# A change to a kernel

A Trainium2 kernel in Tile for eight cores. Each change is traced through the code before it is run; then its result is given, and at the end why.

## The inputs

From the reference program:

~~~python
D_MODEL = 1024
BATCH = 1
SEQ = 256
DEPTH = 2
N_A_LAYERS = max(1, DEPTH // 2)
N_B_LAYERS = DEPTH - N_A_LAYERS
D_RNN = D_MODEL
N_RG_BLOCKS = 8
RG_BW = D_RNN // N_RG_BLOCKS
CONV_WIDTH = 4
RG_C = 8.0
N_HEADS = 8
HEAD_DIM = 128
D_ATTN = N_HEADS * HEAD_DIM
MOBA_BLOCK = 256
MOBA_TOPK = 3
Q_CHUNK = 64
ROPE_THETA = 10000.0
EPS = 1e-6
NEG_INF = -1e30
kernel_name = "hawk_moba_yoco_hybrid"
_drawn_inputs = setup_float32
def setup_float32(seed: int = 0) -> dict:
    key = jax.random.key(0)
    ks = jax.random.split(key, 24)
    f32 = jnp.float32
    nA, nB = N_A_LAYERS, N_B_LAYERS
    def nrm(k, shape, scale):
        return jax.random.normal(k, shape, f32) * scale
    x = jax.random.normal(ks[0], (BATCH, SEQ, D_MODEL), f32)
    a_norm = 1.0 + nrm(ks[1], (nA, D_MODEL), 0.02)
    a_in_w = nrm(ks[2], (nA, D_MODEL, 2 * D_RNN), D_MODEL ** -0.5)
    a_conv_w = nrm(ks[3], (nA, CONV_WIDTH, D_RNN), CONV_WIDTH ** -0.5)
    a_conv_b = nrm(ks[4], (nA, D_RNN), 0.02)
    a_r_w = nrm(ks[5], (nA, N_RG_BLOCKS, RG_BW, RG_BW), RG_BW ** -0.5)
    a_r_b = nrm(ks[6], (nA, D_RNN), 0.02)
    a_i_w = nrm(ks[7], (nA, N_RG_BLOCKS, RG_BW, RG_BW), RG_BW ** -0.5)
    a_i_b = nrm(ks[8], (nA, D_RNN), 0.02)
    a_c = jax.random.uniform(ks[9], (nA, D_RNN), f32, 0.9, 0.999)
    a_base = a_c ** (1.0 / RG_C)
    a_lambda = jnp.log(a_base) - jnp.log1p(-a_base)
    a_out_w = nrm(ks[10], (nA, D_RNN, D_MODEL), D_RNN ** -0.5)
    kv_norm = 1.0 + nrm(ks[11], (D_MODEL,), 0.02)
    kv_w = nrm(ks[12], (D_MODEL, 2 * D_ATTN), D_MODEL ** -0.5)
    k_norm = 1.0 + nrm(ks[13], (HEAD_DIM,), 0.02)
    b_norm = 1.0 + nrm(ks[14], (nB, D_MODEL), 0.02)
    b_in_w = nrm(ks[15], (nB, D_MODEL, 2 * D_ATTN), D_MODEL ** -0.5)
    q_norm = 1.0 + nrm(ks[16], (nB, HEAD_DIM), 0.02)
    b_out_w = nrm(ks[17], (nB, D_ATTN, D_MODEL), D_ATTN ** -0.5)
    return {"x": x, "a_norm": a_norm, "a_in_w": a_in_w, "a_conv_w": a_conv_w, "a_conv_b": a_conv_b,
            "a_r_w": a_r_w, "a_r_b": a_r_b, "a_i_w": a_i_w, "a_i_b": a_i_b, "a_lambda": a_lambda,
            "a_out_w": a_out_w, "kv_norm": kv_norm, "kv_w": kv_w, "k_norm": k_norm,
            "b_norm": b_norm, "b_in_w": b_in_w, "q_norm": q_norm, "b_out_w": b_out_w}
def setup_float32(seed=0):
    import zlib
    import numpy as np
    out = dict(_drawn_inputs(seed))
    spreads = {}
    factors = {'a_norm': 6.02,
     'a_r_b': 8.0,
     'a_i_b': 8.0,
     'kv_norm': 8.0,
     'k_norm': 8.0,
     'b_norm': 8.0,
     'q_norm': 8.0}
    for name, (base, spread) in spreads.items():
        noise = np.random.default_rng([zlib.crc32(name.encode()), seed]).standard_normal(out[name].shape)
        drawn = base * np.exp(spread * noise) if base else spread * noise
        out[name] = __import__('jax').numpy.asarray(drawn.astype(out[name].dtype))
    for name, factor in factors.items():
        out[name] = (out[name] * factor).astype(out[name].dtype)
    return out
def setup_inputs():
    return {k: jnp.asarray(v).astype(jnp.bfloat16) for k, v in setup_float32(0).items()}
~~~

## The kernel

This version passes the check below.

~~~python
import math
import numpy as np
import concourse.bass as bass
from concourse import mybir
BF = mybir.dt.bfloat16
HF = mybir.dt.float16
F32 = mybir.dt.float32
AF = mybir.ActivationFunctionType
ALU = mybir.AluOpType
P = 128
EPS = 1e-6
NEG = -1e30
RG_C = 8.0
SYNC = mybir.DependencyInfo(mybir.DependencyClass.Sync, mybir.DependencyReason.DATA)
def input_shard_spec():
    c = ("core_a", "core_b", "hbm")
    return {
        "a_conv_w": (None, None, c),
        "a_conv_b": (None, c),
        "a_r_w": (None, c, None, None),
        "a_r_b": (None, c),
        "a_i_w": (None, c, None, None),
        "a_i_b": (None, c),
        "a_lambda": (None, c),
        "a_out_w": (None, None, c),
        "b_out_w": (None, None, c),
    }
def rope_table():
    half = 64
    inv = 10000.0 ** (-np.arange(half, dtype=np.float32) / np.float32(half))
    ang = inv[:, None].astype(np.float32) * np.arange(256, dtype=np.float32)[None, :]
    ang = np.concatenate([ang, ang], axis=0)
    return np.stack([np.cos(ang), np.sin(ang)], axis=1).astype(np.float32)
def kernel(tc, ins, outs):
    nc = tc.nc
    tab_d = nc.inline_tensor(rope_table(), name="rope_tab")
    with tc.tile_pool(name="sb", bufs=1) as sb, tc.tile_pool(
        name="ps", bufs=1, space=bass.MemoryType.PSUM
    ) as pp:
        with tc.manual_schedule():
            body(tc, nc, ins, outs[0], tab_d, sb, pp)
def body(tc, nc, ins, out, tab_d, sb, pp):
    def ps(bank, shape, dt=F32):
        return pp.tile(shape, dt, name="ps_" + bank, tag=bank)
    def st(shape, dt, name):
        return sb.tile(shape, dt, name=name)
    V, S, G, PE, SY = nc.vector, nc.scalar, nc.gpsimd, nc.tensor, nc.sync
    x = ins["x"]
    y = [st([P, P], HF, f"y{t}") for t in range(2)]
    yg = [st([P, 8, P], HF, f"yg{t}") for t in range(2)]
    x2b = [st([P, P], HF, f"x2b{t}") for t in range(2)]
    x2g = [st([P, 8, P], HF, f"x2g{t}") for t in range(2)]
    og = [st([P, P], HF, f"og{t}") for t in range(2)]
    ogg = [st([P, 8, P], HF, f"ogg{t}") for t in range(2)]
    ob = [st([P, P], BF, f"ob{t}") for t in range(2)]
    obg = [st([P, 8, P], BF, f"obg{t}") for t in range(2)]
    bufs = yg + x2g + ogg + obg
    xt = [st([P, 1024], BF, f"x{t}") for t in range(2)]
    wA = st([P, 2, 8, P], BF, "wA")
    prmA = st([8, P], BF, "prmA")
    prmB = st([8, P], BF, "prmB")
    prmC = st([18, P], BF, "prmC")
    rw = st([P, 2, P], BF, "rw")
    xc = st([P, 2, P], BF, "xc")
    wAo = st([P, 8, P], BF, "wAo")
    wBo = st([P, 8, P], BF, "wBo")
    W4r = st([P, 4, 8, P], BF, "W4r")
    W4 = st([P, 4, 8, P], HF, "W4")
    tab = st([P, 2, 256], F32, "tab")
    wa_src = ins["a_in_w"][0].rearrange("(k p) n -> p k n", p=P)
    kv_src = ins["kv_w"].rearrange("(k p) n -> p k n", p=P)
    b_src = ins["b_in_w"][0].rearrange("(k p) n -> p k n", p=P)
    ident = st([P, P], BF, "ident")
    mask = st([P, P], BF, "mask")
    rot = st([P, P], BF, "rot")
    idh = st([P, P], HF, "idh")
    ones = st([P, P], BF, "ones")
    onef = st([P, 1], F32, "onef")
    mhalf = st([P, 2], F32, "mhalf")
    epsb = st([P, 1], F32, "epsb")
    xbn = st([P, 4 + 256], HF, "xbn")
    wrm = st([P, 512], BF, "wrm")
    with tc.collective(
        replica_groups=[list(range(8))], shared_outs=[b[:] for b in bufs], sems=8
    ) as cc:
        def gather(i, dst, src):
            inc = cc.remote_dma_broadcast_einops(
                dst[:], src[:], remote_sem=cc.sems[i], repeat="R p f -> S p R f"
            )
            cc.wait_inc(cc.sems[i], inc, acquire=[dst[:]])
        SY.dma_start(xt[0][:], x[0, 0:P, :])
        S.preload_act_table_set("softplus")
        S.dma_start(prmA[:], ins["a_norm"][0].rearrange("(k p) -> k p", p=P))
        SY.dma_start(xt[1][:], x[0, P : 2 * P, :])
        SY.dma_start(prmB[0:4], ins["a_conv_w"][0])
        acol = S.partition_id() * P
        S.dma_start(wA[:, 0], wa_src[:, :, bass.ds(acol, P)])
        SY.dma_start(rw[:, 0], ins["a_r_w"][0, 0])
        SY.dma_start(rw[:, 1], ins["a_i_w"][0, 0])
        S.dma_start(wA[:, 1], wa_src[:, :, bass.ds(acol + 1024, P)])
        col = SY.partition_id() * P
        SY.dma_start(wAo[:], ins["a_out_w"][0].rearrange("(k p) n -> p k n", p=P))
        SY.dma_start(W4r[:, 0], kv_src[:, :, bass.ds(col, P)])
        SY.dma_start(W4r[:, 1], b_src[:, :, bass.ds(col, P)])
        SY.dma_start(xc[:], x[0].rearrange("(t p) d -> p t d", p=P)[:, :, bass.ds(col, P)])
        SY.dma_start(tab[:], tab_d[:, :, :])
        SY.dma_start(W4r[:, 2, 0:4], b_src[:, 0:4, bass.ds(col + 1024, P)])
        V.memset(ones[:], 1.0)
        V.memset(wrm[:], 0.0)
        V.memset(onef[:], 1.0)
        V.memset(mhalf[:], -0.5)
        V.memset(epsb[:], EPS)
        V.memset(xbn[:, 0:4], 0.0)
        G.memset(ident[:], 0.0)
        G.affine_select(
            ident[:], ident[:], pattern=[[-1, P]], base=0, channel_multiplier=1,
            compare_op=ALU.not_equal, fill=1.0,
        )
        for row, nm in ((4, "a_lambda"), (5, "a_r_b"), (6, "a_i_b"), (7, "a_conv_b")):
            G.dma_start(prmB[row : row + 1], ins[nm][:, :])
        wps = ps("h", [P, 512])
        def warm(n, w=512):
            for _ in range(n):
                PE.matmul(wps[:, 0:w], ones[:], wrm[:, 0:w], start=True, stop=True)
        warm(5)
        V.tensor_copy(idh[:], ident[:])
        an = st([P, 8], BF, "an")
        anf = st([P, 8], F32, "anf")
        xT = [st([P, 8, P], HF, f"xT{t}") for t in range(2)]
        ss = st([P, 2], F32, "ss")
        rs = st([P, 2], F32, "rs")
        dg = st([P, 2, P], HF, "dg")
        junk = st([P, 1024], BF, "junk")
        xp = [[ps("bcde"[2 * t + h], [P, 4, P], BF) for h in range(2)] for t in range(2)]
        for k in range(8):
            PE.transpose(xp[0][k // 4][:, k % 4], xt[0][:, k * P : (k + 1) * P], ident[:])
            if k == 1:
                anp = ps("a", [P, 8], BF)
                PE.transpose(anp[:], prmA[:], ident[0:8, 0:8])
        for k in range(8):
            PE.transpose(xp[1][k // 4][:, k % 4], xt[1][:, k * P : (k + 1) * P], ident[:])
        warm(2, 256)
        def evac(t, h):
            ks = slice(4 * h, 4 * h + 4)
            V.tensor_tensor(
                xT[t][:, ks], xp[t][h][:], an[:, ks].unsqueeze(2).to_broadcast([P, 4, P]), ALU.mult
            )
        def rstd(t):
            tt = slice(t, t + 1)
            V.tensor_scalar(ss[:, tt], ss[:, tt], 1.0 / 1024, EPS, ALU.mult, ALU.add)
            G.tensor_tensor(rs[:, tt], ss[:, tt], mhalf[:, tt], ALU.pow)
        V.tensor_copy(an[:], anp[:])
        V.tensor_copy(anf[:], anp[:])
        evac(0, 0)
        evac(0, 1)
        for t in range(2):
            S.activation(junk[:], xt[t][:], AF.Square, accum_out=ss[:, t : t + 1])
        rstd(0)
        evac(1, 0)
        rstd(1)
        V.tensor_scalar(dg[:, 0], ident[:], rs[:, 0:1], None, ALU.mult)
        V.tensor_tensor(
            xT[1][:, 4:6], xp[1][1][:, 0:2], an[:, 4:6].unsqueeze(2).to_broadcast([P, 2, P]), ALU.mult
        )
        for k in (6, 7):
            S.activation(xT[1][:, k], xp[1][1][:, k - 4], AF.Copy, scale=anf[:, k : k + 1])
        prB = ps("a", [P, 8], BF)
        prb = st([P, 8], F32, "prb")
        prh = st([P, 8], BF, "prh")
        rbc_ps = ps("f", [P, 2, P])
        xb_ps = ps("g", [P, 2, P])
        for k in range(8):
            PE.matmul(xb_ps[:, 0], wA[:, 0, k], xT[0][:, k], start=k == 0, stop=k == 7)
        PE.transpose(prB[:], prmB[:], ident[0:8, 0:8])
        PE.matmul(rbc_ps[:, 0], ones[:], dg[:, 0], start=True, stop=True)
        for k in range(8):
            PE.matmul(xb_ps[:, 1], wA[:, 0, k], xT[1][:, k], start=k == 0, stop=k == 7)
        V.tensor_copy(prh[:], prB[:])
        V.tensor_scalar(dg[:, 1], ident[:], rs[:, 1:2], None, ALU.mult)
        PE.matmul(rbc_ps[:, 1], ones[:], dg[:, 1], start=True, stop=True)
        V.tensor_copy(prb[:], prB[:])
        rwk = st([P, 3, 4, P], HF, "rwk")
        for k in range(4):
            V.tensor_scalar(rwk[:, 0, k], rw[:, 0], prb[:, k : k + 1], None, ALU.mult)
        rbc = st([P, 2, P], F32, "rbc")
        sp = st([P, 1], F32, "sp")
        S.copy(rbc[:], rbc_ps[:])
        S.activation(sp[:], prb[:, 4:5], AF.Softplus, scale=-1.0)
        S.preload_act_table_set("exp_and_others")
        V.tensor_tensor(
            xbn[:, 4:260].rearrange("p (t f) -> p t f", t=2), xb_ps[:], rbc[:], ALU.mult
        )
        for k in range(4):
            G.tensor_scalar(rwk[:, 2, k], ident[:], prb[:, k : k + 1], None, ALU.mult)
        ri_ps = ps("b", [P, 2, 256])
        gb_ps = ps("a", [P, 2])
        for g in range(2):
            PE.matmul(gb_ps[:, g : g + 1], rw[:, g], prh[:, 7:8], start=True, stop=True)
        for k in range(4):
            PE.matmul(ri_ps[:, 0], rwk[:, 0, k], xbn[:, 1 + k : 257 + k], start=k == 0, stop=k == 3)
        gb = st([P, 2], F32, "gb")
        sp4 = st([P, 1], F32, "sp4")
        V.tensor_tensor(gb[:], gb_ps[:], prb[:, 5:7], ALU.add)
        V.tensor_scalar(gb[:], gb[:], 0.5, None, ALU.mult)
        V.tensor_scalar(sp4[:], sp[:], RG_C / 2, None, ALU.mult)
        for k in range(4):
            V.tensor_scalar(rwk[:, 1, k], rw[:, 1], prb[:, k : k + 1], None, ALU.mult)
        ii_ps = ps("c", [P, 256])
        for k in range(4):
            PE.matmul(ii_ps[:], rwk[:, 1, k], xbn[:, 1 + k : 257 + k], start=k == 0, stop=k == 3)
        g_ps = ps("d", [P, 2, P])
        cv_ps = ps("e", [P, 256])
        for t in range(2):
            for k in range(8):
                PE.matmul(g_ps[:, t], wA[:, 1, k], xT[t][:, k], start=k == 0, stop=k == 7)
        for k in range(4):
            PE.matmul(cv_ps[:], rwk[:, 2, k], xbn[:, 1 + k : 257 + k], start=k == 0, stop=k == 3)
        for row, nm in ((0, "kv_norm"), (8, "b_norm")):
            src = ins[nm][:] if nm == "kv_norm" else ins[nm][0]
            G.dma_start(prmC[row : row + 8], src.rearrange("(k p) -> k p", p=P))
        G.dma_start(prmC[16:17], ins["k_norm"][:].unsqueeze(0))
        G.dma_start(prmC[17:18], ins["q_norm"][:, :])
        gn = st([P, 2, P], F32, "gn")
        tr = st([P, 256], F32, "tr")
        u = st([P, 256], F32, "u")
        a = st([P, 256], F32, "a")
        tl = st([P, 256], F32, "tl")
        w = st([P, 256], F32, "w")
        ti = st([P, 256], F32, "ti")
        tg = st([P, 2, P], F32, "tg")
        bt = st([P, 256], F32, "bt")
        hs = st([P, 256], F32, "hs")
        S.activation(tr[:], ri_ps[:, 0], AF.Tanh, bias=gb[:, 0:1], scale=0.5)
        V.tensor_scalar(u[:], tr[:], 1.0, sp4[:], ALU.add, ALU.mult)
        S.activation(ti[:], ii_ps[:], AF.Tanh, bias=gb[:, 1:2], scale=0.5)
        S.activation(a[:], u[:], AF.Exp, scale=-1.0)
        S.activation(tl[:], u[:], AF.Tanh)
        V.tensor_tensor(gn[:], g_ps[:], rbc[:], ALU.mult)
        S.activation(tg[:], gn[:], AF.Tanh, scale=0.5)
        S.preload_act_table_set("sqrt_and_others")
        V.tensor_tensor(w[:], a[:], a[:], ALU.mult)
        V.scalar_tensor_tensor(w[:], w[:], 1.0, tl[:], ALU.add, ALU.mult)
        for t in range(2):
            tt = slice(t * P, (t + 1) * P)
            S.activation(w[:, tt], w[:, tt], AF.Sqrt, scale=1.0 / 16)
        S.preload_act_table_set("natural_log_exp_and_others")
        V.tensor_scalar(bt[:], cv_ps[:], prb[:, 7:8], None, ALU.add)
        V.scalar_tensor_tensor(bt[:], ti[:], 1.0, bt[:], ALU.add, ALU.mult)
        V.scalar_tensor_tensor(gn[:], tg[:], 1.0, gn[:], ALU.add, ALU.mult)
        warm(12)
        prC = ps("a", [P, 18], BF)
        PE.transpose(prC[:], prmC[:], ident[0:18, 0:18])
        prc = st([P, 18], F32, "prc")
        V.tensor_copy(prc[:], prC[:])
        V.tensor_scalar(prc[:, 17:18], prc[:, 17:18], 1.0 / math.sqrt(P), None, ALU.mult)
        x2p = [ps("eg"[t], [P, P]) for t in range(2)]
        for t in range(2):
            PE.matmul(x2p[t][:], xc[:, t], ident[:], start=True, stop=False)
        warm(6)
        for t in range(2):
            tt = slice(t * P, (t + 1) * P)
            V.tensor_tensor(bt[:, tt], bt[:, tt], w[:, tt], ALU.mult)
            V.tensor_tensor_scan(
                hs[:, tt], a[:, tt], bt[:, tt],
                0.0 if t == 0 else hs[:, t * P - 1 : t * P], ALU.mult, ALU.add,
            )
            yi = V.tensor_tensor(y[t][:], hs[:, tt], gn[:, t], ALU.mult)
            gather(t, yg[t], y[t])
        d = SY.dma_start(W4r[:, 2, 4:8], b_src[:, 4:8, bass.ds(col + 1024, P)])
        tc.add_manual_dep(d.ins, yi.ins.name, SYNC, reason="send first")
        G.memset(mask[:], 0.0)
        G.affine_select(
            mask[:], mask[:], pattern=[[-1, P]], base=0, channel_multiplier=1,
            compare_op=ALU.is_ge, fill=NEG,
        )
        G.memset(rot[:], 0.0)
        G.affine_select(
            rot[:], rot[:], pattern=[[-1, P]], base=-64, channel_multiplier=1,
            compare_op=ALU.not_equal, fill=-1.0,
        )
        G.affine_select(
            rot[:], rot[:], pattern=[[-1, P]], base=64, channel_multiplier=1,
            compare_op=ALU.not_equal, fill=1.0,
        )
        def foldv(z, k, c0):
            V.tensor_scalar(W4[:, z, k], W4r[:, z, k], prc[:, c0 + k : c0 + k + 1], None, ALU.mult)
        def folds(z, k, c0):
            S.activation(W4[:, z, k], W4r[:, z, k], AF.Copy, scale=prc[:, c0 + k : c0 + k + 1])
        for k in range(8):
            foldv(0, k, 0)
        for k in range(8):
            folds(1, k, 8)
        for t in range(2):
            for k in range(8):
                PE.matmul(x2p[t][:], wAo[:, k], yg[t][:, k], start=False, stop=k == 7)
            if t == 0:
                warm(2)
            xi = S.copy(x2b[t][:], x2p[t][:])
            gather(2 + t, x2g[t], x2b[t])
        for k in range(8):
            foldv(2, k, 8)
        d = SY.dma_start(W4r[:, 3], kv_src[:, :, bass.ds(col + 1024, P)])
        tc.add_manual_dep(d.ins, xi.ins.name, SYNC, reason="send first")
        SY.dma_start(wBo[:], ins["b_out_w"][0].rearrange("(k p) n -> p k n", p=P))
        warm(4)
        def pair(shape, dt, nm):
            return [st(shape, dt, f"{nm}{t}") for t in range(2)]
        sq = pair([P, 8, P], HF, "sq")
        usq = pair([P, 2, P], BF, "usq")
        t1 = pair([P, 2, P], HF, "t1")
        t2 = pair([P, 2, P], HF, "t2")
        mes = pair([P, P], BF, "mes")
        rr = pair([P, 2, P], F32, "rr")
        rxb = pair([P, P], F32, "rxb")
        kqn = pair([P, 2, P], HF, "kqn")
        ve = pair([P, P], HF, "ve")
        gx = pair([P, P], F32, "gx")
        ge = pair([P, P], F32, "ge")
        gs = pair([P, P], F32, "gs")
        mx = pair([P, 1], F32, "mx")
        den = pair([P, 1], F32, "den")
        rd = pair([P, 1], F32, "rd")
        rx = pair([P, 1], F32, "rx")
        pr = pair([P, 2, P], HF, "pr")
        dp = pair([P, P], HF, "dp")
        pT = pair([P, 2, P], HF, "pT")
        kq = [ps("ba"[t], [P, 2, P]) for t in range(2)]
        ms, un, rp, gv, sc, pp_, op = ([None, None] for _ in range(7))
        def mm_kq(t, z):
            for k in range(8):
                PE.matmul(kq[t][:, z], W4[:, z, k], x2g[t][:, k], start=k == 0, stop=k == 7)
        def do_sq(t):
            V.tensor_tensor(sq[t][:], x2g[t][:], x2g[t][:], ALU.mult)
        def mm_ms(t):
            ms[t] = ps("ch"[t], [P, P + 1])
            for k in range(8):
                PE.matmul(ms[t][:, 0:P], ones[:], sq[t][:, k], start=k == 0, stop=k == 7)
        def do_mes(t):
            V.tensor_scalar(mes[t][:], ms[t][:, 0:P], EPS / 1024, EPS * EPS, ALU.mult, ALU.add)
        def do_usq(t):
            S.activation(usq[t][:], kq[t][:], AF.Square)
        def do_t(t, dst, c):
            for z in range(2):
                V.scalar_tensor_tensor(
                    dst[t][:, z], kq[t][:, z], prc[:, 16 + z : 17 + z],
                    tab[:, c, t * P : (t + 1) * P], ALU.mult, ALU.mult,
                )
        def mm_un(t):
            un[t] = ps("dc"[t], [P, 2, P])
            PE.matmul(un[t][:], ones[:], mes[t][:].unsqueeze(1).to_broadcast([P, 2, P]), start=True, stop=False)
            PE.matmul(un[t][:], ones[:], usq[t][:], start=False, stop=True)
        def do_rr(t):
            S.activation(rr[t][:], un[t][:], AF.Ln, scale=1.0 / P)
            S.activation(rr[t][:], rr[t][:], AF.Exp, scale=-0.5)
        def do_rx(t):
            S.activation(rxb[t][:], ms[t][:, 0:P], AF.Ln, scale=1.0 / 1024, bias=epsb[:])
            S.activation(rxb[t][:], rxb[t][:], AF.Exp, scale=-0.5)
        def mm_rp(t):
            rp[t] = ps("e", [P, 2, P])
            PE.matmul(rp[t][:], ident[:], t1[t][:], start=True, stop=False)
            PE.matmul(rp[t][:], rot[:], t2[t][:], start=False, stop=True)
        def do_kqn(t):
            V.tensor_tensor(kqn[t][:], rp[t][:], rr[t][:], ALU.mult)
        def mm_rx(t):
            PE.matmul(ms[t][:, P : P + 1], rxb[t][0:1, :], onef[0:1, :], start=True, stop=True)
        def mm_g(t):
            gv[t] = ps("fb"[t], [P, 2, P])
            for k in range(8):
                PE.matmul(gv[t][:, 0], W4[:, 2, k], x2g[t][:, k], start=k == 0, stop=k == 7)
        def mm_v(t):
            for k in range(8):
                PE.matmul(gv[t][:, 1], x2g[t][:, k], W4[:, 3, k], start=k == 0, stop=k == 7)
        def mm_sc(t):
            n = t + 1
            sc[t] = ps("gc"[t], [P, 2, P])
            PE.matmul(sc[t][:, t], ident[:], mask[:], start=True, stop=False)
            PE.matmul(sc[t][:, t], kqn[t][:, 1], kqn[t][:, 0], start=False, stop=True)
            if t:
                PE.matmul(sc[t][:, 0], kqn[t][:, 1], kqn[0][:, 0], start=True, stop=True)
        def do_mx(t):
            V.reduce_max(
                mx[t][:], sc[t][:, 0 : t + 1].rearrange("p j f -> p (j f)"),
                axis=mybir.AxisListType.X, negate=True,
            )
        def do_p(t):
            S.activation(
                pr[t][:, 0 : t + 1], sc[t][:, 0 : t + 1], AF.Exp, bias=mx[t][:], accum_out=den[t][:]
            )
        def do_dp(t):
            V.reciprocal(rd[t][:], den[t][:])
            V.tensor_scalar(dp[t][:], idh[:], rd[t][:], None, ALU.mult)
        def mm_pT(t):
            pp_[t] = ps("da"[t], [P, 2, P])
            for j in range(t + 1):
                PE.matmul(pp_[t][:, j], pr[t][:, j], dp[t][:], start=True, stop=True)
        def do_pT(t):
            V.tensor_copy(pT[t][:, 0 : t + 1], pp_[t][:, 0 : t + 1])
        def do_gx(t):
            V.tensor_tensor(gx[t][:], gv[t][:, 0], rxb[t][:], ALU.mult)
            V.tensor_scalar(ge[t][:], gx[t][:], -80.0, None, ALU.max)
        def do_ge(t):
            S.activation(ge[t][:], ge[t][:], AF.Exp, scale=-1.0)
            S.activation(ge[t][:], ge[t][:], AF.Ln, bias=1.0)
            S.activation(ge[t][:], ge[t][:], AF.Exp, scale=-1.0)
        def do_gs(t):
            V.tensor_tensor(gs[t][:], gx[t][:], ge[t][:], ALU.mult)
        def do_rxc(t):
            V.tensor_copy(rx[t][:], ms[t][:, P : P + 1])
        def do_ve(t):
            S.activation(ve[t][:], gv[t][:, 1], AF.Copy, scale=rx[t][:])
        def mm_pv(t):
            op[t] = ps("ge"[t], [P, P])
            for j in range(t + 1):
                PE.matmul(op[t][:], ve[j][:], pT[t][:, j], start=j == 0, stop=j == t)
        def do_og(t):
            V.tensor_tensor(og[t][:], op[t][:], gs[t][:], ALU.mult)
            gather(4 + t, ogg[t], og[t])
        do_sq(0)
        mm_kq(0, 0)
        mm_ms(0)
        mm_kq(0, 1)
        do_mes(0)
        do_usq(0)
        do_t(0, t1, 0)
        do_t(0, t2, 1)
        mm_kq(1, 0)
        mm_un(0)
        do_rr(0)
        mm_kq(1, 1)
        mm_rp(0)
        do_rx(0)
        do_sq(1)
        do_kqn(0)
        mm_ms(1)
        do_usq(1)
        mm_sc(0)
        mm_g(0)
        mm_rx(0)
        do_t(1, t1, 0)
        do_mx(0)
        do_rxc(0)
        do_p(0)
        do_mes(1)
        do_t(1, t2, 1)
        mm_un(1)
        do_rr(1)
        do_dp(0)
        mm_rp(1)
        mm_pT(0)
        do_rx(1)
        do_gx(0)
        do_ge(0)
        do_pT(0)
        for k in range(8):
            foldv(3, k, 0)
        do_kqn(1)
        mm_v(0)
        mm_sc(1)
        do_mx(1)
        do_p(1)
        do_gs(0)
        do_ve(0)
        mm_g(1)
        mm_v(1)
        mm_pv(0)
        do_og(0)
        mm_rx(1)
        do_dp(1)
        do_rxc(1)
        do_gx(1)
        do_ve(1)
        do_ge(1)
        mm_pT(1)
        do_pT(1)
        do_gs(1)
        mm_pv(1)
        do_og(1)
        fp = [ps("fb"[t], [P, P]) for t in range(2)]
        for t in range(2):
            PE.matmul(fp[t][:], x2b[t][:], idh[:], start=True, stop=False)
        for t in range(2):
            for k in range(8):
                PE.matmul(fp[t][:], ogg[t][:, k], wBo[:, k], start=False, stop=k == 7)
            S.copy(ob[t][:], fp[t][:])
            gather(6 + t, obg[t], ob[t])
        for t in range(2):
            SY.dma_start(
                out[0, t * P : (t + 1) * P, :], obg[t][:].rearrange("p k n -> p (k n)")
            )
~~~

## The check

Each version is built for the chip and then run in the instruction-level simulator with its race detector on. The run must end, and the outputs must be finite and agree with the reference within bounds. A version can fail by a data race, a semaphore race, a deadlock, NaN or inf, wrong values, a read of memory that it has not written, or a refusal by the build. The simulator fills memory that was never written with NaN and refuses most reads of bytes that still belong to an earlier tile. Tile gives a tile its slot at its first write; tiles of one tag take their slots in the order in which the code first writes them, while other ready work may be reordered; a deadlock over slots is found when the kernel is built. The race detector takes semaphore waits and drains, with what follows from them, as order. Queue order serves between TensorE's matmuls and transposes, except in the row-tile case below; on another engine it does not order a compute instruction's write after an earlier compute instruction's read, whatever the distance. It also counts as data races, when nothing orders them, two engines on one PSUM bank and 32-partition quadrant, reads included; two matmuls from different row tiles of one tiling mode into one bank and quadrant; and two Pool instructions in which different Q7 cores both read or both write the same 16 partitions, the cores being counted from each operand's start partition. A wait on an engine's compute instruction covers its earlier compute instructions. Most reads of SBUF or PSUM bytes last written under another tensor's name are refused, padding included.

## Change 1, to the kernel above

~~~diff
--- before.py
+++ after.py
@@ -30,7 +30,7 @@
     inv = 10000.0 ** (-np.arange(half, dtype=np.float32) / np.float32(half))
     ang = inv[:, None].astype(np.float32) * np.arange(256, dtype=np.float32)[None, :]
     ang = np.concatenate([ang, ang], axis=0)
-    return np.stack([np.cos(ang), np.sin(ang)], axis=1).astype(np.float32)
+    return np.stack([np.cos(ang), np.sin(ang)], axis=1).astype(np.float16)
 def kernel(tc, ins, outs):
     nc = tc.nc
     tab_d = nc.inline_tensor(rope_table(), name="rope_tab")
@@ -61,12 +61,11 @@
     prmB = st([8, P], BF, "prmB")
     prmC = st([18, P], BF, "prmC")
     rw = st([P, 2, P], BF, "rw")
-    xc = st([P, 2, P], BF, "xc")
     wAo = st([P, 8, P], BF, "wAo")
     wBo = st([P, 8, P], BF, "wBo")
     W4r = st([P, 4, 8, P], BF, "W4r")
     W4 = st([P, 4, 8, P], HF, "W4")
-    tab = st([P, 2, 256], F32, "tab")
+    tab = st([P, 2, 256], HF, "tab")
     wa_src = ins["a_in_w"][0].rearrange("(k p) n -> p k n", p=P)
     kv_src = ins["kv_w"].rearrange("(k p) n -> p k n", p=P)
     b_src = ins["b_in_w"][0].rearrange("(k p) n -> p k n", p=P)
@@ -78,8 +77,158 @@
     onef = st([P, 1], F32, "onef")
     mhalf = st([P, 2], F32, "mhalf")
     epsb = st([P, 1], F32, "epsb")
+    eps2 = st([P, 1], F32, "eps2")
     xbn = st([P, 4 + 256], HF, "xbn")
     wrm = st([P, 512], BF, "wrm")
+    SY.dma_start(xt[0][:, 0:512], x[0, 0:P, 0:512])
+    S.preload_act_table_set("softplus")
+    S.dma_start(prmA[:], ins["a_norm"][0].rearrange("(k p) -> k p", p=P))
+    SY.dma_start(xt[0][:, 512:1024], x[0, 0:P, 512:1024])
+    SY.dma_start(xt[1][:], x[0, P : 2 * P, :])
+    acol = S.partition_id() * P
+    S.dma_start(wA[:, 0], wa_src[:, :, bass.ds(acol, P)])
+    SY.dma_start(prmB[0:4], ins["a_conv_w"][0])
+    SY.dma_start(rw[:, 0], ins["a_r_w"][0, 0])
+    SY.dma_start(rw[:, 1], ins["a_i_w"][0, 0])
+    S.dma_start(wA[:, 1], wa_src[:, :, bass.ds(acol + 1024, P)])
+    col = SY.partition_id() * P
+    pcol = PE.partition_id() * P
+    SY.dma_start(prmC[0:8], ins["kv_norm"].rearrange("(k p) -> k p", p=P))
+    SY.dma_start(prmC[8:16], ins["b_norm"][0].rearrange("(k p) -> k p", p=P))
+    SY.dma_start(prmC[16:17], ins["k_norm"][:].unsqueeze(0))
+    SY.dma_start(prmC[17:18], ins["q_norm"][:, :])
+    SY.dma_start(W4r[:, 0], kv_src[:, :, bass.ds(col, P)])
+    SY.dma_start(tab[:], tab_d[:, :, :])
+    SY.dma_start(W4r[:, 1], b_src[:, :, bass.ds(col, P)])
+    SY.dma_start(wAo[:], ins["a_out_w"][0].rearrange("(k p) n -> p k n", p=P))
+    SY.dma_start(W4r[:, 2, 0:4], b_src[:, 0:4, bass.ds(col + 1024, P)])
+    V.memset(ones[:], 1.0)
+    V.memset(wrm[:], 0.0)
+    V.memset(onef[:], 1.0)
+    V.memset(mhalf[:], -0.5)
+    V.memset(epsb[:], EPS)
+    V.memset(eps2[:], EPS * EPS)
+    V.memset(xbn[:, 0:4], 0.0)
+    G.memset(ident[:], 0.0)
+    G.affine_select(
+        ident[:], ident[:], pattern=[[-1, P]], base=0, channel_multiplier=1,
+        compare_op=ALU.not_equal, fill=1.0,
+    )
+    for row, nm in ((4, "a_lambda"), (5, "a_r_b"), (6, "a_i_b"), (7, "a_conv_b")):
+        G.dma_start(prmB[row : row + 1], ins[nm][:, :])
+    G.memset(mask[:], 0.0)
+    G.affine_select(
+        mask[:], mask[:], pattern=[[-1, P]], base=0, channel_multiplier=1,
+        compare_op=ALU.is_ge, fill=NEG,
+    )
+    G.memset(rot[:], 0.0)
+    wps = ps("h", [P, 512])
+    def warm(n, w=512):
+        for _ in range(n):
+            PE.matmul(wps[:, 0:w], ones[:], wrm[:, 0:w], start=True, stop=True)
+    warm(4)
+    V.tensor_copy(idh[:], ident[:])
+    an = st([P, 8], BF, "an")
+    xT = [st([P, 8, P], HF, f"xT{t}") for t in range(2)]
+    ss = st([P, 2], F32, "ss")
+    rs = st([P, 2], F32, "rs")
+    dg = st([P, 2, P], HF, "dg")
+    junk = st([P, 1024], BF, "junk")
+    xp = [[ps("bcde"[2 * t + h], [P, 4, P], BF) for h in range(2)] for t in range(2)]
+    for k in range(8):
+        PE.transpose(xp[0][k // 4][:, k % 4], xt[0][:, k * P : (k + 1) * P], ident[:])
+        if k == 1:
+            anp = ps("a", [P, 8], BF)
+            PE.transpose(anp[:], prmA[:], ident[0:8, 0:8])
+    for k in range(8):
+        PE.transpose(xp[1][k // 4][:, k % 4], xt[1][:, k * P : (k + 1) * P], ident[:])
+    prB = ps("a", [P, 8], BF)
+    PE.transpose(prB[:], prmB[:], ident[0:8, 0:8])
+    warm(2)
+    def evac(t, h):
+        ks = slice(4 * h, 4 * h + 4)
+        V.tensor_tensor(
+            xT[t][:, ks], xp[t][h][:], an[:, ks].unsqueeze(2).to_broadcast([P, 4, P]), ALU.mult
+        )
+    def rstd(t):
+        tt = slice(t, t + 1)
+        V.tensor_scalar(ss[:, tt], ss[:, tt], 1.0 / 1024, EPS, ALU.mult, ALU.add)
+        G.tensor_tensor(rs[:, tt], ss[:, tt], mhalf[:, tt], ALU.pow)
+    prb = st([P, 8], F32, "prb")
+    prh = st([P, 8], BF, "prh")
+    rwk = st([P, 3, 4, P], HF, "rwk")
+    V.tensor_copy(an[:], anp[:])
+    evac(0, 0)
+    evac(0, 1)
+    for t in range(2):
+        S.activation(junk[:], xt[t][:], AF.Square, accum_out=ss[:, t : t + 1])
+    rstd(0)
+    evac(1, 0)
+    V.tensor_copy(prb[:], prB[:])
+    V.tensor_copy(prh[:], prB[:])
+    rstd(1)
+    for k in range(2):
+        G.tensor_scalar(rwk[:, 2, k], ident[:], prb[:, k : k + 1], None, ALU.mult)
+    evac(1, 1)
+    for t in range(2):
+        V.tensor_scalar(dg[:, t], ident[:], rs[:, t : t + 1], None, ALU.mult)
+    sp = st([P, 1], F32, "sp")
+    S.activation(sp[:], prb[:, 4:5], AF.Softplus, scale=-1.0)
+    S.preload_act_table_set("exp_and_others")
+    rbc_ps = ps("f", [P, 2, P])
+    xb_ps = ps("g", [P, 2, P])
+    for k in range(8):
+        PE.matmul(xb_ps[:, 0], wA[:, 0, k], xT[0][:, k], start=k == 0, stop=k == 7)
+    for t in range(2):
+        PE.matmul(rbc_ps[:, t], ones[:], dg[:, t], start=True, stop=True)
+    for k in range(8):
+        PE.matmul(xb_ps[:, 1], wA[:, 0, k], xT[1][:, k], start=k == 0, stop=k == 7)
+    for k in range(4):
+        V.tensor_scalar(rwk[:, 0, k], rw[:, 0], prb[:, k : k + 1], None, ALU.mult)
+    rbc = st([P, 2, P], F32, "rbc")
+    S.copy(rbc[:], rbc_ps[:])
+    V.tensor_tensor(
+        xbn[:, 4:260].rearrange("p (t f) -> p t f", t=2), xb_ps[:], rbc[:], ALU.mult
+    )
+    for k in range(2, 4):
+        G.tensor_scalar(rwk[:, 2, k], ident[:], prb[:, k : k + 1], None, ALU.mult)
+    ri_ps = ps("b", [P, 2, 256])
+    gb_ps = ps("a", [P, 2])
+    for g in range(2):
+        PE.matmul(gb_ps[:, g : g + 1], rw[:, g], prh[:, 7:8], start=True, stop=True)
+    warm(1)
+    prC = ps("d", [P, 18], BF)
+    PE.transpose(prC[:], prmC[:], ident[0:18, 0:18])
+    for k in range(4):
+        PE.matmul(ri_ps[:, 0], rwk[:, 0, k], xbn[:, 1 + k : 257 + k], start=k == 0, stop=k == 3)
+    gb = st([P, 2], F32, "gb")
+    sp4 = st([P, 1], F32, "sp4")
+    V.tensor_tensor(gb[:], gb_ps[:], prb[:, 5:7], ALU.add)
+    V.tensor_scalar(gb[:], gb[:], 0.5, None, ALU.mult)
+    V.tensor_scalar(sp4[:], sp[:], RG_C / 2, None, ALU.mult)
+    for k in range(4):
+        V.tensor_scalar(rwk[:, 1, k], rw[:, 1], prb[:, k : k + 1], None, ALU.mult)
+    ii_ps = ps("c", [P, 256])
+    for k in range(4):
+        PE.matmul(ii_ps[:], rwk[:, 1, k], xbn[:, 1 + k : 257 + k], start=k == 0, stop=k == 3)
+    prc = st([P, 18], F32, "prc")
+    V.tensor_copy(prc[:], prC[:])
+    V.tensor_scalar(prc[:, 17:18], prc[:, 17:18], 1.0 / math.sqrt(P), None, ALU.mult)
+    g_ps = ps("d", [P, 2, P])
+    cv_ps = ps("e", [P, 256])
+    for t in range(2):
+        for k in range(8):
+            PE.matmul(g_ps[:, t], wA[:, 1, k], xT[t][:, k], start=k == 0, stop=k == 7)
+    for k in range(4):
+        PE.matmul(cv_ps[:], rwk[:, 2, k], xbn[:, 1 + k : 257 + k], start=k == 0, stop=k == 3)
+    G.affine_select(
+        rot[:], rot[:], pattern=[[-1, P]], base=-64, channel_multiplier=1,
+        compare_op=ALU.not_equal, fill=-1.0,
+    )
+    G.affine_select(
+        rot[:], rot[:], pattern=[[-1, P]], base=64, channel_multiplier=1,
+        compare_op=ALU.not_equal, fill=1.0,
+    )
     with tc.collective(
         replica_groups=[list(range(8))], shared_outs=[b[:] for b in bufs], sems=8
     ) as cc:
@@ -88,138 +237,6 @@
                 dst[:], src[:], remote_sem=cc.sems[i], repeat="R p f -> S p R f"
             )
             cc.wait_inc(cc.sems[i], inc, acquire=[dst[:]])
-        SY.dma_start(xt[0][:], x[0, 0:P, :])
-        S.preload_act_table_set("softplus")
-        S.dma_start(prmA[:], ins["a_norm"][0].rearrange("(k p) -> k p", p=P))
-        SY.dma_start(xt[1][:], x[0, P : 2 * P, :])
-        SY.dma_start(prmB[0:4], ins["a_conv_w"][0])
-        acol = S.partition_id() * P
-        S.dma_start(wA[:, 0], wa_src[:, :, bass.ds(acol, P)])
-        SY.dma_start(rw[:, 0], ins["a_r_w"][0, 0])
-        SY.dma_start(rw[:, 1], ins["a_i_w"][0, 0])
-        S.dma_start(wA[:, 1], wa_src[:, :, bass.ds(acol + 1024, P)])
-        col = SY.partition_id() * P
-        SY.dma_start(wAo[:], ins["a_out_w"][0].rearrange("(k p) n -> p k n", p=P))
-        SY.dma_start(W4r[:, 0], kv_src[:, :, bass.ds(col, P)])
-        SY.dma_start(W4r[:, 1], b_src[:, :, bass.ds(col, P)])
-        SY.dma_start(xc[:], x[0].rearrange("(t p) d -> p t d", p=P)[:, :, bass.ds(col, P)])
-        SY.dma_start(tab[:], tab_d[:, :, :])
-        SY.dma_start(W4r[:, 2, 0:4], b_src[:, 0:4, bass.ds(col + 1024, P)])
-        V.memset(ones[:], 1.0)
-        V.memset(wrm[:], 0.0)
-        V.memset(onef[:], 1.0)
-        V.memset(mhalf[:], -0.5)
-        V.memset(epsb[:], EPS)
-        V.memset(xbn[:, 0:4], 0.0)
-        G.memset(ident[:], 0.0)
-        G.affine_select(
-            ident[:], ident[:], pattern=[[-1, P]], base=0, channel_multiplier=1,
-            compare_op=ALU.not_equal, fill=1.0,
-        )
-        for row, nm in ((4, "a_lambda"), (5, "a_r_b"), (6, "a_i_b"), (7, "a_conv_b")):
-            G.dma_start(prmB[row : row + 1], ins[nm][:, :])
-        wps = ps("h", [P, 512])
-        def warm(n, w=512):
-            for _ in range(n):
-                PE.matmul(wps[:, 0:w], ones[:], wrm[:, 0:w], start=True, stop=True)
-        warm(5)
-        V.tensor_copy(idh[:], ident[:])
-        an = st([P, 8], BF, "an")
-        anf = st([P, 8], F32, "anf")
-        xT = [st([P, 8, P], HF, f"xT{t}") for t in range(2)]
-        ss = st([P, 2], F32, "ss")
-        rs = st([P, 2], F32, "rs")
-        dg = st([P, 2, P], HF, "dg")
-        junk = st([P, 1024], BF, "junk")
-        xp = [[ps("bcde"[2 * t + h], [P, 4, P], BF) for h in range(2)] for t in range(2)]
-        for k in range(8):
-            PE.transpose(xp[0][k // 4][:, k % 4], xt[0][:, k * P : (k + 1) * P], ident[:])
-            if k == 1:
-                anp = ps("a", [P, 8], BF)
-                PE.transpose(anp[:], prmA[:], ident[0:8, 0:8])
-        for k in range(8):
-            PE.transpose(xp[1][k // 4][:, k % 4], xt[1][:, k * P : (k + 1) * P], ident[:])
-        warm(2, 256)
-        def evac(t, h):
-            ks = slice(4 * h, 4 * h + 4)
-            V.tensor_tensor(
-                xT[t][:, ks], xp[t][h][:], an[:, ks].unsqueeze(2).to_broadcast([P, 4, P]), ALU.mult
-            )
-        def rstd(t):
-            tt = slice(t, t + 1)
-            V.tensor_scalar(ss[:, tt], ss[:, tt], 1.0 / 1024, EPS, ALU.mult, ALU.add)
-            G.tensor_tensor(rs[:, tt], ss[:, tt], mhalf[:, tt], ALU.pow)
-        V.tensor_copy(an[:], anp[:])
-        V.tensor_copy(anf[:], anp[:])
-        evac(0, 0)
-        evac(0, 1)
-        for t in range(2):
-            S.activation(junk[:], xt[t][:], AF.Square, accum_out=ss[:, t : t + 1])
-        rstd(0)
-        evac(1, 0)
-        rstd(1)
-        V.tensor_scalar(dg[:, 0], ident[:], rs[:, 0:1], None, ALU.mult)
-        V.tensor_tensor(
-            xT[1][:, 4:6], xp[1][1][:, 0:2], an[:, 4:6].unsqueeze(2).to_broadcast([P, 2, P]), ALU.mult
-        )
-        for k in (6, 7):
-            S.activation(xT[1][:, k], xp[1][1][:, k - 4], AF.Copy, scale=anf[:, k : k + 1])
-        prB = ps("a", [P, 8], BF)
-        prb = st([P, 8], F32, "prb")
-        prh = st([P, 8], BF, "prh")
-        rbc_ps = ps("f", [P, 2, P])
-        xb_ps = ps("g", [P, 2, P])
-        for k in range(8):
-            PE.matmul(xb_ps[:, 0], wA[:, 0, k], xT[0][:, k], start=k == 0, stop=k == 7)
-        PE.transpose(prB[:], prmB[:], ident[0:8, 0:8])
-        PE.matmul(rbc_ps[:, 0], ones[:], dg[:, 0], start=True, stop=True)
-        for k in range(8):
-            PE.matmul(xb_ps[:, 1], wA[:, 0, k], xT[1][:, k], start=k == 0, stop=k == 7)
-        V.tensor_copy(prh[:], prB[:])
-        V.tensor_scalar(dg[:, 1], ident[:], rs[:, 1:2], None, ALU.mult)
-        PE.matmul(rbc_ps[:, 1], ones[:], dg[:, 1], start=True, stop=True)
-        V.tensor_copy(prb[:], prB[:])
-        rwk = st([P, 3, 4, P], HF, "rwk")
-        for k in range(4):
-            V.tensor_scalar(rwk[:, 0, k], rw[:, 0], prb[:, k : k + 1], None, ALU.mult)
-        rbc = st([P, 2, P], F32, "rbc")
-        sp = st([P, 1], F32, "sp")
-        S.copy(rbc[:], rbc_ps[:])
-        S.activation(sp[:], prb[:, 4:5], AF.Softplus, scale=-1.0)
-        S.preload_act_table_set("exp_and_others")
-        V.tensor_tensor(
-            xbn[:, 4:260].rearrange("p (t f) -> p t f", t=2), xb_ps[:], rbc[:], ALU.mult
-        )
-        for k in range(4):
-            G.tensor_scalar(rwk[:, 2, k], ident[:], prb[:, k : k + 1], None, ALU.mult)
-        ri_ps = ps("b", [P, 2, 256])
-        gb_ps = ps("a", [P, 2])
-        for g in range(2):
-            PE.matmul(gb_ps[:, g : g + 1], rw[:, g], prh[:, 7:8], start=True, stop=True)
-        for k in range(4):
-            PE.matmul(ri_ps[:, 0], rwk[:, 0, k], xbn[:, 1 + k : 257 + k], start=k == 0, stop=k == 3)
-        gb = st([P, 2], F32, "gb")
-        sp4 = st([P, 1], F32, "sp4")
-        V.tensor_tensor(gb[:], gb_ps[:], prb[:, 5:7], ALU.add)
-        V.tensor_scalar(gb[:], gb[:], 0.5, None, ALU.mult)
-        V.tensor_scalar(sp4[:], sp[:], RG_C / 2, None, ALU.mult)
-        for k in range(4):
-            V.tensor_scalar(rwk[:, 1, k], rw[:, 1], prb[:, k : k + 1], None, ALU.mult)
-        ii_ps = ps("c", [P, 256])
-        for k in range(4):
-            PE.matmul(ii_ps[:], rwk[:, 1, k], xbn[:, 1 + k : 257 + k], start=k == 0, stop=k == 3)
-        g_ps = ps("d", [P, 2, P])
-        cv_ps = ps("e", [P, 256])
-        for t in range(2):
-            for k in range(8):
-                PE.matmul(g_ps[:, t], wA[:, 1, k], xT[t][:, k], start=k == 0, stop=k == 7)
-        for k in range(4):
-            PE.matmul(cv_ps[:], rwk[:, 2, k], xbn[:, 1 + k : 257 + k], start=k == 0, stop=k == 3)
-        for row, nm in ((0, "kv_norm"), (8, "b_norm")):
-            src = ins[nm][:] if nm == "kv_norm" else ins[nm][0]
-            G.dma_start(prmC[row : row + 8], src.rearrange("(k p) -> k p", p=P))
-        G.dma_start(prmC[16:17], ins["k_norm"][:].unsqueeze(0))
-        G.dma_start(prmC[17:18], ins["q_norm"][:, :])
         gn = st([P, 2, P], F32, "gn")
         tr = st([P, 256], F32, "tr")
         u = st([P, 256], F32, "u")
@@ -247,16 +264,19 @@
         V.tensor_scalar(bt[:], cv_ps[:], prb[:, 7:8], None, ALU.add)
         V.scalar_tensor_tensor(bt[:], ti[:], 1.0, bt[:], ALU.add, ALU.mult)
         V.scalar_tensor_tensor(gn[:], tg[:], 1.0, gn[:], ALU.add, ALU.mult)
-        warm(12)
-        prC = ps("a", [P, 18], BF)
-        PE.transpose(prC[:], prmC[:], ident[0:18, 0:18])
-        prc = st([P, 18], F32, "prc")
-        V.tensor_copy(prc[:], prC[:])
-        V.tensor_scalar(prc[:, 17:18], prc[:, 17:18], 1.0 / math.sqrt(P), None, ALU.mult)
+        def foldv(z, k, c0):
+            V.tensor_scalar(W4[:, z, k], W4r[:, z, k], prc[:, c0 + k : c0 + k + 1], None, ALU.mult)
+        def foldg(z, k, c0):
+            G.tensor_scalar(W4[:, z, k], W4r[:, z, k], prc[:, c0 + k : c0 + k + 1], None, ALU.mult)
+        def folds(z, k, c0):
+            S.activation(W4[:, z, k], W4r[:, z, k], AF.Copy, scale=prc[:, c0 + k : c0 + k + 1])
+        for k in range(4):
+            foldg(0, k, 0)
+        warm(8)
         x2p = [ps("eg"[t], [P, P]) for t in range(2)]
         for t in range(2):
-            PE.matmul(x2p[t][:], xc[:, t], ident[:], start=True, stop=False)
-        warm(6)
+            PE.matmul(x2p[t][:], xt[t][:, bass.ds(pcol, P)], ident[:], start=True, stop=False)
+        warm(8)
         for t in range(2):
             tt = slice(t * P, (t + 1) * P)
             V.tensor_tensor(bt[:, tt], bt[:, tt], w[:, tt], ALU.mult)
@@ -268,28 +288,17 @@
             gather(t, yg[t], y[t])
         d = SY.dma_start(W4r[:, 2, 4:8], b_src[:, 4:8, bass.ds(col + 1024, P)])
         tc.add_manual_dep(d.ins, yi.ins.name, SYNC, reason="send first")
-        G.memset(mask[:], 0.0)
-        G.affine_select(
-            mask[:], mask[:], pattern=[[-1, P]], base=0, channel_multiplier=1,
-            compare_op=ALU.is_ge, fill=NEG,
-        )
-        G.memset(rot[:], 0.0)
-        G.affine_select(
-            rot[:], rot[:], pattern=[[-1, P]], base=-64, channel_multiplier=1,
-            compare_op=ALU.not_equal, fill=-1.0,
-        )
-        G.affine_select(
-            rot[:], rot[:], pattern=[[-1, P]], base=64, channel_multiplier=1,
-            compare_op=ALU.not_equal, fill=1.0,
-        )
-        def foldv(z, k, c0):
-            V.tensor_scalar(W4[:, z, k], W4r[:, z, k], prc[:, c0 + k : c0 + k + 1], None, ALU.mult)
-        def folds(z, k, c0):
-            S.activation(W4[:, z, k], W4r[:, z, k], AF.Copy, scale=prc[:, c0 + k : c0 + k + 1])
-        for k in range(8):
+        CG = st([P, 2, 256], F32, "CG")
+        SG = st([P, 2, 256], F32, "SG")
+        for z in range(2):
+            for T, c in ((CG, 0), (SG, 1)):
+                S.activation(T[:, z], tab[:, c], AF.Copy, scale=prc[:, 16 + z : 17 + z])
+        for k in range(4, 8):
             foldv(0, k, 0)
         for k in range(8):
-            folds(1, k, 8)
+            foldv(1, k, 8)
+        for k in range(4):
+            foldv(2, k, 8)
         for t in range(2):
             for k in range(8):
                 PE.matmul(x2p[t][:], wAo[:, k], yg[t][:, k], start=False, stop=k == 7)
@@ -297,8 +306,6 @@
                 warm(2)
             xi = S.copy(x2b[t][:], x2p[t][:])
             gather(2 + t, x2g[t], x2b[t])
-        for k in range(8):
-            foldv(2, k, 8)
         d = SY.dma_start(W4r[:, 3], kv_src[:, :, bass.ds(col + 1024, P)])
         tc.add_manual_dep(d.ins, xi.ins.name, SYNC, reason="send first")
         SY.dma_start(wBo[:], ins["b_out_w"][0].rearrange("(k p) n -> p k n", p=P))
@@ -336,19 +343,15 @@
             for k in range(8):
                 PE.matmul(ms[t][:, 0:P], ones[:], sq[t][:, k], start=k == 0, stop=k == 7)
         def do_mes(t):
-            V.tensor_scalar(mes[t][:], ms[t][:, 0:P], EPS / 1024, EPS * EPS, ALU.mult, ALU.add)
+            S.activation(mes[t][:], ms[t][:, 0:P], AF.Identity, scale=EPS / 1024, bias=eps2[:])
         def do_usq(t):
             S.activation(usq[t][:], kq[t][:], AF.Square)
-        def do_t(t, dst, c):
-            for z in range(2):
-                V.scalar_tensor_tensor(
-                    dst[t][:, z], kq[t][:, z], prc[:, 16 + z : 17 + z],
-                    tab[:, c, t * P : (t + 1) * P], ALU.mult, ALU.mult,
-                )
+        def do_t(t, dst, T):
+            V.tensor_tensor(dst[t][:], kq[t][:], T[:, :, t * P : (t + 1) * P], ALU.mult)
         def mm_un(t):
             un[t] = ps("dc"[t], [P, 2, P])
-            PE.matmul(un[t][:], ones[:], mes[t][:].unsqueeze(1).to_broadcast([P, 2, P]), start=True, stop=False)
-            PE.matmul(un[t][:], ones[:], usq[t][:], start=False, stop=True)
+            PE.matmul(un[t][:], ones[:], usq[t][:], start=True, stop=False)
+            PE.matmul(un[t][:], ones[:], mes[t][:].unsqueeze(1).to_broadcast([P, 2, P]), start=False, stop=True)
         def do_rr(t):
             S.activation(rr[t][:], un[t][:], AF.Ln, scale=1.0 / P)
             S.activation(rr[t][:], rr[t][:], AF.Exp, scale=-0.5)
@@ -397,13 +400,13 @@
             V.tensor_copy(pT[t][:, 0 : t + 1], pp_[t][:, 0 : t + 1])
         def do_gx(t):
             V.tensor_tensor(gx[t][:], gv[t][:, 0], rxb[t][:], ALU.mult)
-            V.tensor_scalar(ge[t][:], gx[t][:], -80.0, None, ALU.max)
+            G.tensor_scalar(ge[t][:], gx[t][:], -80.0, None, ALU.max)
         def do_ge(t):
             S.activation(ge[t][:], ge[t][:], AF.Exp, scale=-1.0)
             S.activation(ge[t][:], ge[t][:], AF.Ln, bias=1.0)
             S.activation(ge[t][:], ge[t][:], AF.Exp, scale=-1.0)
         def do_gs(t):
-            V.tensor_tensor(gs[t][:], gx[t][:], ge[t][:], ALU.mult)
+            G.tensor_tensor(gs[t][:], gx[t][:], ge[t][:], ALU.mult)
         def do_rxc(t):
             V.tensor_copy(rx[t][:], ms[t][:, P : P + 1])
         def do_ve(t):
@@ -417,57 +420,60 @@
             gather(4 + t, ogg[t], og[t])
         do_sq(0)
         mm_kq(0, 0)
+        mm_kq(0, 1)
         mm_ms(0)
-        mm_kq(0, 1)
+        do_usq(0)
+        do_sq(1)
         do_mes(0)
-        do_usq(0)
-        do_t(0, t1, 0)
-        do_t(0, t2, 1)
+        do_t(0, t1, CG)
+        do_t(0, t2, SG)
         mm_kq(1, 0)
         mm_un(0)
         do_rr(0)
+        mm_rp(0)
         mm_kq(1, 1)
-        mm_rp(0)
+        mm_ms(1)
+        for k in range(4, 8):
+            foldv(2, k, 8)
+        do_usq(1)
+        do_kqn(0)
+        do_mes(1)
         do_rx(0)
-        do_sq(1)
-        do_kqn(0)
-        mm_ms(1)
-        do_usq(1)
         mm_sc(0)
+        mm_un(1)
+        do_t(1, t1, CG)
+        do_mx(0)
+        do_t(1, t2, SG)
         mm_g(0)
         mm_rx(0)
-        do_t(1, t1, 0)
-        do_mx(0)
+        mm_rp(1)
+        do_p(0)
+        do_rr(1)
+        do_gx(0)
         do_rxc(0)
-        do_p(0)
-        do_mes(1)
-        do_t(1, t2, 1)
-        mm_un(1)
-        do_rr(1)
         do_dp(0)
-        mm_rp(1)
+        do_rx(1)
         mm_pT(0)
-        do_rx(1)
-        do_gx(0)
+        do_kqn(1)
         do_ge(0)
+        mm_sc(1)
+        mm_g(1)
+        mm_rx(1)
         do_pT(0)
         for k in range(8):
             foldv(3, k, 0)
-        do_kqn(1)
+            if k == 3:
+                do_mx(1)
+        do_gs(0)
         mm_v(0)
-        mm_sc(1)
-        do_mx(1)
         do_p(1)
-        do_gs(0)
         do_ve(0)
-        mm_g(1)
-        mm_v(1)
+        do_gx(1)
+        do_rxc(1)
         mm_pv(0)
         do_og(0)
-        mm_rx(1)
+        mm_v(1)
         do_dp(1)
-        do_rxc(1)
-        do_gx(1)
         do_ve(1)
         do_ge(1)
         mm_pT(1)
~~~

### Trace

1. The diff, hunk by hunk.
 - `rope_table` returns float16, and `tab` becomes HF `[P,2,256]`. `xc` is dropped.
 - `eps2` is added. The front end (loads, transposes, rms, gates) moves above `with tc.collective`. `xt[0]` loads in two halves, and `prmC` loads on SY. `mask` and `rot` are built early on G. `anf` is gone and `evac(1, 1)` is whole. `prB` (tag a) is transposed earlier, and `prC` moves from tag a to tag d.
 - Inside the collective, the old front end is deleted.
 - `foldg` puts `W4[:,0,0:4]` on G. The residual matmul reads `xt[t][:, bass.ds(pcol, P)]`, and warm counts change.
 - `CG` and `SG` `[P,2,256]` F32 are made on S. V folds z=0 (4..7), z=1 and z=2 (0..3).
 - The old z=2 fold block goes.
 - `do_mes` moves to S with `bias=eps2`. `do_t` uses `CG`/`SG`. `mm_un` swaps its two matmuls.
 - `do_gx`'s max and `do_gs` move to G.
 - The attention calls are reordered. This touches tags a to h.

2. Loads and new names. `xt[0][:, 0:512]` and `[:, 512:1024]` cover all 1024 columns. `prmC` rows 0:8, 8:16, 16 and 17 are 18 rows, all read by `PE.transpose(prC[:], prmC[:], ...)`. `prmB` rows 0:4 come from SY and 4 to 7 from G. `eps2` is memset before `do_mes`. `anf` has no reader left, nor has `xc`. The table and `tab` are both 2-byte float16, so the SY DMA does not cast, which the Trainium skill allows only from GpSimd. All bytes are written under their own names.

3. Does `xt[t][:, bass.ds(pcol, P)]` hold the same data as `xc[:, t]`? `xc` held rows t*128.. and columns col..col+127 of x; `xt[t]` holds the same rows and all columns, with pcol = partition_id*128 taken on PE itself. The greatest index is 7*128+127 = 1023, inside the tile. The values agree.

4. Folds. z=0: G does k 0..3, V does 4..7. z=1: V does 0..7 with c0=8. z=2: V does 0..3, then 4..7 before `mm_g(0)`. z=3: V does 0..7 before `mm_v(0)`. Each block is folded once. `W4r[:,2,4:8]` arrives by the later SY DMA and is tracked. G operands here (`W4r`, `prc`, `ident`, `prb`, `gx`, `ge`, `gs`) are SBUF, so the rule that GpSimd cannot touch PSUM holds; `gv` in `do_gx` is still read by V.

5. Numerics. `CG[:,z]` is cos times `prc[:,16+z]`, so `kq*CG` equals the old product, with cos rounded to 11 significant bits. `mes` is ms*EPS/1024 + EPS² as before, with Identity instead of mult/add. `mm_un` now starts with `usq` (start=True over all `[P,2,P]`) and then adds `mes`; the first matmul covers the whole output, so nothing is dropped. No value fault.

6. Tag a. Order of first writes: `anp`, `prB`, `gb_ps`, `kq[1]`, `pp_[1]`. `prB` is written on PE before `V.tensor_copy(an[:], anp[:])` stands in the text. Can that stick? The reader of `anp` is on V, behind memsets and `V.tensor_copy(idh[:], ident[:])`, none of which needs PE work after `prB`. PE stalls at `prB` until V copies, then goes on. V's `evac`s need only `xp`, whose transposes precede `prB`. No cycle.

7. Tag d: `xp[1][0]` (read by `evac(1, 0)`), `prC` (read by `V.tensor_copy(prc[:], prC[:])`), `g_ps`, `un[0]`, `pp_[0]`. `g_ps` waits for the `prc` copy on V; before it V needs `gb_ps`, `sp`, `ri`'s inputs and `xb_ps`, all earlier on PE. It closes.

8. Tags b, e, f, g and h. b: `xp[0][0]`, `ri_ps`, `kq[0]`, `gv[1]`, `fp[1]`. `gv[1]` in `mm_g(1)` follows `do_t(0, ...)` and `do_usq(0)`. e: `xp[1][1]`, `cv_ps`, `x2p[0]`, `rp[0]`, `rp[1]`, `op[1]`; `do_kqn(0)` stands before `mm_rp(1)`. f: `rbc_ps`, `gv[0]`, `fp[0]`. g: `xb_ps`, `x2p[1]`, `sc[0]`, `op[0]`; `do_p(0)` stands before `mm_pv(0)`. h: `wps`, `ms[1]`; the last warm precedes `mm_ms(1)`. All have their predecessors' users earlier in the text.

9. Tag c: `xp[0][1]`, `ii_ps`, `ms[0]`, `un[1]`, `sc[1]`. `ms = ps("ch"[t], [P, P + 1])` gives `ms[0]` bank c; `un[t] = ps("dc"[t], ...)` gives `un[1]` bank c. With `bufs=1` there is one slot. Users of `ms[0]`: `mm_ms(0)`, `do_mes(0)`, `do_rx(0)`, then `PE.matmul(ms[t][:, P : P + 1], rxb[t][0:1, :], ...)` in `mm_rx(0)`, then `do_rxc(0)` on V.
 The old calls ran `mm_rx(0)`, ..., `do_rxc(0)`, ..., `mm_un(1)`. The new calls run `do_rx(0)`, `mm_sc(0)`, `mm_un(1)`, ..., `mm_g(0)`, `mm_rx(0)`, ..., `do_rxc(0)`.

10. Does that close as step 6 did? `un[1]`'s first write, `PE.matmul(un[t][:], ones[:], usq[t][:], start=True, ...)`, needs slot c, which is free only after `mm_rx(0)` and `do_rxc(0)`. `mm_rx(0)` is on the same engine, PE, and stands behind `mm_un(1)` by `mm_un(1)`'s two matmuls plus eight of `mm_g(0)`. The whole body is under `with tc.manual_schedule():`, and its hand-interleaved calls are the queue order. If PE keeps that order, `mm_un(1)` waits for a release needing `mm_rx(0)`, and `mm_rx(0)` waits behind `mm_un(1)`: a cycle in one queue. It could close only if the scheduler pulls `mm_rx(0)`, whose operand `rxb[0]` is ready, ahead of the stalled matmul. The printed lines do not show how far `manual_schedule` allows that.

11. The other reordered places. `mm_sc(1)` takes c after `do_rr(1)`, which reads `un[1]`. `mm_pT(0)` takes d after `do_rr(0)`. `do_mx(1)` inside the z=3 fold loop follows `mm_sc(1)`. On G, `do_gx(1)`'s max stands before the send of `do_og(0)`, and needs `mm_g(1)` and `rxb[1]`, both earlier. No second cycle appears.

12. Moving the front end above the collective leaves `gather`, `cc.sems[i]` and the eight sends 0..7 unchanged, each with its own semaphore; the front end touches none of the shared `bufs`. No wait is lost with the move.

13. Weighing. Values, legality and semaphores close. The one unclosed place is bank c: `ms[0]` still has a PE write ahead of it when PE is asked to write `un[1]` into the same single slot. Under an in-order PE queue this sticks on every schedule and would be met at the build, before any data question. Reordering of ready work could save it, so the forecast is a slot deadlock with some doubt.

Verdict before the run: it deadlocks (chance of passing: 27 in 100).

### Result

The version deadlocked.

~~~text
concourse.bass_interp.DeadlockException: Deadlock detected!
Tile ps_c_565 (needed by I-566, InstMatmult from kernel.py::353) is waiting for a slot of tag 'c' of pool 'ps' (bufs=1); all of that tag's slots are held by ps_c_506.
If the tiles on a line above must be live at the same time, raise bufs= for their tag or give some of them another tag.
Core 0, ins I-567, InstMatmult from kernel.py::354 deadlocked waiting for instruction I-566, InstMatmult from kernel.py::353 to start in instruction I-567
Core 0, ins I-572, InstMatmult from kernel.py::372 deadlocked waiting for instruction I-567, InstMatmult from kernel.py::354 to start in instruction I-572
Core 0, ins I-573, InstMatmult from kernel.py::372 deadlocked waiting for instruction I-572, InstMatmult from kernel.py::372 to start in instruction I-573
Core 0, ins I-574, InstMatmult from kernel.py::372 deadlocked waiting for instruction I-573, InstMatmult from kernel.py::372 to start in instruction I-574
Core 0, ins I-580, InstMatmult from kernel.py::368 deadlocked waiting for instruction I-579, InstMatmult from kernels/tile_own_5
~~~

## Trying a fix

Steps 9 and 10 found it: `ps_c_565`, first written by I-566 at line 353, is `un[1]`; `ps_c_506` is `ms[0]`. I-580 at line 368, where the message is cut, is `mm_rx(0)`. `do_rxc(0)` must also precede `do_gx(0)`, which needs `mm_g(0)` behind I-566.

~~~diff
--- before.py
+++ after.py
@@ -441,4 +441,6 @@
         do_rx(0)
         mm_sc(0)
+        mm_rx(0)
+        do_rxc(0)
         mm_un(1)
         do_t(1, t1, CG)
@@ -446,10 +448,8 @@
         do_t(1, t2, SG)
         mm_g(0)
-        mm_rx(0)
         mm_rp(1)
         do_p(0)
         do_rr(1)
         do_gx(0)
-        do_rxc(0)
         do_dp(0)
         do_rx(1)
~~~

`mm_rx(0)` needs only `rxb[0]` and `onef`, and `do_rxc(0)` needs only `mm_rx(0)`, so bank c is freed before PE is asked for `un[1]`. `mm_sc(1)` then takes it after `do_rr(1)`. The later slots of tags a, b, d, e, f, g and h close in the new queue order. Left over is what the deadlock hid: the stationary operand at `pcol`, the float16 table and Identity on ScalarE. Passing is likely. Chance of passing: 86 in 100.

The patched version passed the check.

The pass confirms that tag `c` gives up its slot once `mm_rx(0)` and `do_rxc(0)` stand before `mm_un(1)`; the patched version was not run on a chip. No run tested moving `mm_rx(0)` alone. This cures the fault for the check. It gives up issuing `mm_un(1)`, and what follows it, before the column copy. Giving `un[1]` tag `d` would likely serve too, untested.

## Why change 1 failed

PSUM tag `c` has one slot, since the pool has `bufs=1`. A tile keeps its slot until its last write and read are done, and with a single slot, on a queue kept in order, neither may stand behind the first write of the tag's next tile. That includes the column that `mm_rx` adds late. In the kernel before the change `mm_rx(0)` and `do_rxc(0)` stood before `mm_un(1)`, so the slot could be released in time.

On a chip. The build stops while the instructions are being ordered, so no program exists and nothing reaches a chip.

The trace in hindsight. The forecast was right, and by the real cause. Steps 9 and 10 decided it, and the result settles what step 10 left open: `mm_rx(0)` was not pulled ahead of the stalled matmul.

Step 10 gives only half of the way out. With `mm_rx(0)` ahead, `do_rxc(0)` would still stand behind `do_gx(0)` on V, which needs `mm_g(0)`, placed behind `mm_un(1)`. Step 11's "No second cycle appears" passes over this V queue; by the code it is a second way round, though no run showed it alone. The patched version moves both calls.

Step 7 is false in "`gb_ps`, `sp`, `ri`'s inputs and `xb_ps`, all earlier on PE": `sp` is written by `S.activation(sp[:], ...)`, and `xbn` and `rwk[:, 0]` by V. Its conclusion holds, since none of these needs `g_ps`.

To carry over. When calls on one engine are reordered over single-slot PSUM tags, list for each tag every engine's last write and read of the old tile, including a late extra column, and check that none is queued, on its own engine or through another, behind the new tile's first write.
